# A change to a kernel

A Trainium2 kernel in Tile for eight cores. Each change is traced through the code before it is run; then its result is given, and at the end why.

## The inputs

From the reference program:

~~~python
D_MODEL = 1024
BATCH = 1
SEQ = 256
DEPTH = 2
N_EVEN = (DEPTH + 1) // 2
N_ODD = DEPTH // 2
HEAD_DIM = 64
N_HEADS = D_MODEL // HEAD_DIM
N_KV_HEADS = 4
GROUP = N_HEADS // N_KV_HEADS
Q_WIDTH = N_HEADS * HEAD_DIM
KV_WIDTH = N_KV_HEADS * HEAD_DIM
QKV_WIDTH = Q_WIDTH + 2 * KV_WIDTH
WINDOW = 128
BLOCK = 128
NEG_INF = -1e30
POOL_WINDOWS = (2, 4, 8, 16)
N_POOL_GROUPS = len(POOL_WINDOWS)
POOL_GROUP_DIM = D_MODEL // N_POOL_GROUPS
D_FF = 2816
N_EXPERTS = 8
TOP_K = 2
D_FF_EXPERT = 3584
RMS_EPS = 1e-5
kernel_name = "hybrid_swa_sink_alibi_pool_moe_trunk"
_drawn_inputs = setup_float32
def setup_float32(seed: int = 0) -> dict:
    key = jax.random.key(0)
    ks = jax.random.split(key, 24)
    f32 = jnp.float32
    nrm = lambda k, shape, scale: jax.random.normal(k, shape, f32) * scale
    gain = lambda k, shape: 1.0 + 0.05 * jax.random.normal(k, shape, f32)
    return {
        "x": jax.random.normal(ks[0], (BATCH, SEQ, D_MODEL), f32),
        "attn_norm": gain(ks[1], (N_EVEN, D_MODEL)),
        "attn_w_qkv": nrm(ks[2], (N_EVEN, D_MODEL, QKV_WIDTH), D_MODEL ** -0.5),
        "attn_sinks": nrm(ks[3], (N_EVEN, N_HEADS), 0.5),
        "attn_w_o": nrm(ks[4], (N_EVEN, Q_WIDTH, D_MODEL), Q_WIDTH ** -0.5),
        "ffn_norm": gain(ks[5], (N_EVEN, D_MODEL)),
        "ffn_w_gate": nrm(ks[6], (N_EVEN, D_MODEL, D_FF), D_MODEL ** -0.5),
        "ffn_w_up": nrm(ks[7], (N_EVEN, D_MODEL, D_FF), D_MODEL ** -0.5),
        "ffn_w_down": nrm(ks[8], (N_EVEN, D_FF, D_MODEL), D_FF ** -0.5),
        "pool_norm": gain(ks[9], (N_ODD, D_MODEL)),
        "pool_w": nrm(ks[10], (N_ODD, N_POOL_GROUPS, POOL_GROUP_DIM, POOL_GROUP_DIM), POOL_GROUP_DIM ** -0.5),
        "pool_scale": gain(ks[11], (N_ODD, D_MODEL)),
        "moe_norm": gain(ks[12], (N_ODD, D_MODEL)),
        "moe_w_router": nrm(ks[13], (N_ODD, D_MODEL, N_EXPERTS), D_MODEL ** -0.5),
        "moe_w_gate": nrm(ks[14], (N_ODD, N_EXPERTS, D_MODEL, D_FF_EXPERT), D_MODEL ** -0.5),
        "moe_w_up": nrm(ks[15], (N_ODD, N_EXPERTS, D_MODEL, D_FF_EXPERT), D_MODEL ** -0.5),
        "moe_w_down": nrm(ks[16], (N_ODD, N_EXPERTS, D_FF_EXPERT, D_MODEL), D_FF_EXPERT ** -0.5),
        "final_norm": gain(ks[17], (D_MODEL,)),
    }
def setup_float32(seed=0):
    import zlib
    import numpy as np
    out = dict(_drawn_inputs(seed))
    spreads = {}
    factors = {}
    for name, (base, spread) in spreads.items():
        noise = np.random.default_rng([zlib.crc32(name.encode()), seed]).standard_normal(out[name].shape)
        drawn = base * np.exp(spread * noise) if base else spread * noise
        out[name] = __import__('jax').numpy.asarray(drawn.astype(out[name].dtype))
    for name, factor in factors.items():
        out[name] = (out[name] * factor).astype(out[name].dtype)
    return out
def setup_inputs():
    return {k: jnp.asarray(v).astype(jnp.bfloat16) for k, v in setup_float32(0).items()}
~~~

## The kernel

This version passes the check below.

~~~python
import numpy as np
import ml_dtypes
from concourse import mybir
import concourse.bass as bass
A3 = ("core_a", "core_b", "hbm")
G8 = [list(range(8))]
BF = mybir.dt.bfloat16
F32 = mybir.dt.float32
AF = mybir.ActivationFunctionType
OP = mybir.AluOpType
EPS = 1e-5
C = 128
def input_shard_spec():
    return {
        "attn_sinks": (None, A3),
        "attn_w_o": (None, None, A3),
        "ffn_w_gate": (None, None, A3),
        "ffn_w_up": (None, None, A3),
        "ffn_w_down": (None, A3, None),
        "moe_w_gate": (None, A3, None, None),
        "moe_w_up": (None, A3, None, None),
        "moe_w_down": (None, A3, None, None),
    }
def _tables():
    q = np.arange(128)[:, None]
    key = np.arange(256)[None, :]
    dist = np.zeros((128, 2, 256), np.float32)
    for b in range(2):
        d = b * 128 + q - key
        dist[:, b, :] = np.where((d >= 0) & (d < 128), d, 1e33)
    slopes = np.exp2(-8.0 * np.arange(1, 17) / 16).astype(np.float32)
    core = np.zeros((8, 128, 2 + 8 + 256), np.float32)
    for r in range(8):
        core[r, :, 0:2] = -slopes[2 * r : 2 * r + 2]
        core[r, :, 2 + r] = 1.0
        tok = np.arange(32) + 32 * r
        for k in range(8):
            w = (2, 4, 8, 16)[k // 2]
            core[r, :, 10 + k * 32 : 10 + (k + 1) * 32] = 1.0 / np.minimum(tok + 1, w)
    bf = np.zeros((128, 3, 128), np.float32)
    bf[:, 0, :] = np.eye(128)
    bf[:, 1, :] = np.triu(np.ones((128, 128)), 1)
    bf[:, 2, :] = np.arange(128)[None, :]
    return dist.reshape(128, 512), core, bf.astype(ml_dtypes.bfloat16)
def kernel(tc, ins, outs):
    nc = tc.nc
    pid = nc.sync.partition_id()
    t_dist, t_core, t_bf = _tables()
    d_dist = nc.inline_tensor(t_dist, name="t_dist")
    d_core = nc.inline_tensor(t_core, name="t_core")
    d_bf = nc.inline_tensor(t_bf, name="t_bf")
    seq = []
    def exchange(dst, src, **kw):
        seq.append(0)
        with tc.collective(replica_groups=G8, shared_outs=[dst], sems=1, stream=f"e{len(seq)}") as cc:
            (r,) = cc.sems
            inc = cc.remote_dma_broadcast_einops(dst, src, remote_sem=r, **kw)
            cc.wait_inc(r, inc, acquire=[dst])
    with tc.sbuf_pool(name="keep", bufs=1) as kp, tc.psum_pool(name="ps", bufs=1) as pp:
        wg = kp.tile([128, 8, 3584], BF, name="wg")
        wu = kp.tile([128, 8, 3584], BF, name="wu")
        cbf = kp.tile([128, 3, 128], BF, name="cbf")
        core = kp.tile([128, 266], F32, name="core")
        gain = kp.tile([128, 48], F32, name="gain")
        eps = kp.tile([128, 1], F32, name="eps")
        onesb = kp.tile([128, 128], BF, name="onesb")
        x3T = kp.tile([128, 8, 32], F32, name="x3T")
        ident = cbf[:, 0, :]
        def ps(tag, shape, dt, name):
            return pp.tile(shape, dt, tag=tag, name=name)
        with tc.sbuf_pool(name="front", bufs=1) as fp:
            x_sb = fp.tile([128, 2, 1024], BF, name="x_sb", tag="T1")
            xv = ins["x"][0, :, :].rearrange("(t p) f -> p t f", p=128)
            for t in range(2):
                nc.sync.dma_start(out=x_sb[:, t, :], in_=xv[:, t, :])
            nc.gpsimd.dma_start(out=cbf[:], in_=d_bf[:, :, :])
            wqkv = fp.tile([128, 8, 320], BF, name="wqkv", tag="W6")
            wv_ = ins["attn_w_qkv"][0, :, :].rearrange("(k p) c -> p k c", p=128)
            nc.sync.dma_start(out=wqkv[:, :, 0:128], in_=wv_[:, :, bass.ds(pid * 128, 128)])
            kcol = (pid // 2) * 64
            nc.sync.dma_start(out=wqkv[:, :, 128:192], in_=wv_[:, :, bass.ds(kcol + 1024, 64)])
            nc.sync.dma_start(out=wqkv[:, :, 256:320], in_=wv_[:, :, bass.ds(kcol + 1280, 64)])
            g_raw = fp.tile([48, 128], BF, name="g_raw")
            for i, n in enumerate(["attn_norm", "ffn_norm", "pool_norm", "pool_scale", "moe_norm", "final_norm"]):
                src = ins[n][:] if n == "final_norm" else ins[n][0, :]
                nc.scalar.dma_start(out=g_raw[8 * i : 8 * i + 8, :], in_=src.rearrange("(k p) -> k p", p=128))
            nc.sync.dma_start(out=core[:], in_=d_core[bass.ds(pid, 1), :, :].rearrange("o p c -> (o p) c"))
            dist = fp.tile([128, 512], F32, name="dist")
            nc.gpsimd.dma_start(out=dist[:], in_=d_dist[:, :])
            xo = fp.tile([128, 2, 128], BF, name="xo")
            nc.sync.dma_start(out=xo[:], in_=xv[:, :, bass.ds(pid * 128, 128)])
            sink = fp.tile([128, 2], BF, name="sink")
            nc.gpsimd.dma_start(out=sink[:], in_=ins["attn_sinks"][0:1, :].partition_broadcast(128).rearrange("p o c -> p (o c)") if False else ins["attn_sinks"][0, :].partition_broadcast(128))
            wo = fp.tile([128, 8, 128], BF, name="wo")
            nc.sync.dma_start(out=wo[:], in_=ins["attn_w_o"][0, :, :].rearrange("(k p) c -> p k c", p=128))
            fg = fp.tile([128, 8, 352], BF, name="fg")
            fu = fp.tile([128, 8, 352], BF, name="fu")
            fd = fp.tile([128, 3, 1024], BF, name="fd")
            nc.sync.dma_start(out=fg[:], in_=ins["ffn_w_gate"][0, :, :].rearrange("(k p) c -> p k c", p=128))
            nc.sync.dma_start(out=fu[:], in_=ins["ffn_w_up"][0, :, :].rearrange("(k p) c -> p k c", p=128))
            nc.sync.dma_start(out=fd[:, 0:2, :], in_=ins["ffn_w_down"][0, 0:256, :].rearrange("(k p) c -> p k c", p=128))
            nc.sync.dma_start(out=fd[0:96, 2, :], in_=ins["ffn_w_down"][0, 256:352, :])
            wp = fp.tile([128, 4, 2, 256], BF, name="wp")
            nc.sync.dma_start(out=wp[:], in_=ins["pool_w"][0, :, :, :].rearrange("g (c p) d -> p g c d", p=128))
            wr = fp.tile([128, 8, 8], BF, name="wr")
            nc.gpsimd.dma_start(out=wr[:], in_=ins["moe_w_router"][0, :, :].rearrange("(k p) e -> p k e", p=128))
            mg = ins["moe_w_gate"][0, 0, :, :].rearrange("(k p) c -> p k c", p=128)
            mu = ins["moe_w_up"][0, 0, :, :].rearrange("(k p) c -> p k c", p=128)
            for j in range(7):
                for w, m_ in ((wg, mg), (wu, mu)):
                    for k in range(8):
                        nc.sync.dma_start(out=w[:, k, j * 512 : (j + 1) * 512], in_=m_[:, k, j * 512 : (j + 1) * 512])
            nc.vector.memset(eps[:], EPS)
            nc.vector.memset(onesb[:], 1.0)
            gp = ps("a", [128, 48], BF, "gp")
            nc.tensor.transpose(gp[:], g_raw[:], cbf[0:48, 0, 0:48])
            nc.vector.tensor_copy(out=gain[:], in_=gp[:])
            ssq = fp.tile([128, 2], F32, name="ssq")
            junk = fp.tile([128, 1024], BF, name="junk", tag="u0")
            junk2 = fp.tile([128, 1024], BF, name="junk2", tag="u1")
            nc.scalar.activation(out=junk[:], in_=x_sb[:, 0, :], func=AF.Square, accum_out=ssq[:, 0:1])
            nc.vector.scalar_tensor_tensor(out=junk2[:], in0=x_sb[:, 1, :], scalar=1.0, in1=x_sb[:, 1, :], op0=OP.mult, op1=OP.mult, accum_out=ssq[:, 1:2])
            rs = fp.tile([128, 2], F32, name="rs")
            nc.scalar.activation(out=rs[:], in_=ssq[:], func=AF.Sqrt, scale=1.0 / 1024, bias=eps[:])
            nc.vector.reciprocal(out=rs[:], in_=rs[:])
            xn = fp.tile([128, 2, 1024], BF, name="xn", tag="T2")
            xnT = fp.tile([128, 8, 256], BF, name="xnT", tag="T3")
            for t in range(2):
                nc.vector.tensor_scalar(out=xn[:, t, :], in0=x_sb[:, t, :], scalar1=rs[:, t : t + 1], scalar2=None, op0=OP.mult)
                xp = ps("bc"[t], [128, 8, 128], BF, f"xp{t}")
                for k in range(8):
                    nc.tensor.transpose(xp[:, k, :], xn[:, t, k * 128 : (k + 1) * 128], ident)
                nc.vector.tensor_tensor(out=xnT[:, :, t * 128 : (t + 1) * 128], in0=xp[:], in1=gain[:, 0:8].unsqueeze(2).to_broadcast([128, 8, 128]), op=OP.mult)
            xop = ps("d", [128, 2, 128], BF, "xop")
            for t in range(2):
                nc.tensor.transpose(xop[:, t, :], xo[:, t, :], ident)
            xoT = fp.tile([128, 256], F32, name="xoT")
            nc.scalar.copy(out=xoT[:], in_=xop[:].rearrange("p t c -> p (t c)"))
            nc.vector.tensor_copy(out=wqkv[:, :, 192:256], in_=wqkv[:, :, 128:192])
            qp = ps("e", [128, 256], F32, "qp")
            kpp = ps("f", [128, 256], F32, "kpp")
            vp = ps("g", [128, 2, 64], F32, "vp")
            for k in range(8):
                nc.tensor.matmul(qp[:], lhsT=wqkv[:, k, 0:128], rhs=xnT[:, k, :], start=(k == 0), stop=(k == 7))
            for k in range(8):
                nc.tensor.matmul(kpp[:], lhsT=wqkv[:, k, 128:256], rhs=xnT[:, k, :], start=(k == 0), stop=(k == 7))
            for t in range(2):
                for k in range(8):
                    nc.tensor.matmul(vp[:, t, :], lhsT=xnT[:, k, t * 128 : (t + 1) * 128], rhs=wqkv[:, k, 256:320], start=(k == 0), stop=(k == 7))
            qT = fp.tile([128, 256], BF, name="qT")
            kT = fp.tile([128, 256], BF, name="kT")
            v = fp.tile([128, 2, 64], BF, name="v")
            nc.scalar.activation(out=qT[:], in_=qp[:], func=AF.Copy, scale=0.125)
            nc.vector.tensor_copy(out=kT[:], in_=kpp[:])
            nc.scalar.copy(out=v[:], in_=vp[:])
            sk = fp.tile([128, 2], F32, name="sk")
            nc.vector.tensor_copy(out=sk[:], in_=sink[:])
            m = fp.tile([128, 2, 2], F32, name="m")
            den = fp.tile([128, 2, 2], F32, name="den")
            sd = fp.tile([128, 2, 2], F32, name="sd")
            oT = fp.tile([128, 256], BF, name="oT")
            for hh in range(2):
                lo = 64 * hh
                sp = ps("ab"[hh], [128, 2, 256], F32, f"sp{hh}")
                for b in range(2):
                    nc.tensor.matmul(sp[:, b, :], lhsT=qT[lo : lo + 64, b * 128 : (b + 1) * 128], rhs=kT[lo : lo + 64, :], start=True, stop=True)
                sb = fp.tile([128, 2, 256], F32, name=f"sb{hh}", tag=f"u{hh}")
                nc.vector.scalar_tensor_tensor(out=sb[:].rearrange("p b k -> p (b k)"), in0=dist[:], scalar=core[:, hh : hh + 1], in1=sp[:].rearrange("p b k -> p (b k)"), op0=OP.mult, op1=OP.add)
                nc.vector.tensor_reduce(out=m[:, hh, :], in_=sb[:], axis=mybir.AxisListType.X, op=OP.max)
                nc.vector.tensor_scalar(out=m[:, hh, :], in0=m[:, hh, :], scalar1=sk[:, hh : hh + 1], scalar2=-1.0, op0=OP.max, op1=OP.mult)
                p = fp.tile([128, 2, 256], F32, name=f"p{hh}")
                for b in range(2):
                    nc.scalar.activation(out=p[:, b, :], in_=sb[:, b, :], func=AF.Exp, bias=m[:, hh, b : b + 1], accum_out=den[:, hh, b : b + 1])
                    nc.scalar.activation(out=sd[:, hh, b : b + 1], in_=sk[:, hh : hh + 1], func=AF.Exp, bias=m[:, hh, b : b + 1])
                nc.vector.tensor_tensor(out=den[:, hh, :], in0=den[:, hh, :], in1=sd[:, hh, :], op=OP.add)
                nc.vector.reciprocal(out=den[:, hh, :], in_=den[:, hh, :])
                pb = fp.tile([128, 2, 256], BF, name=f"pb{hh}")
                nc.vector.tensor_tensor(out=pb[:], in0=p[:], in1=den[:, hh, :].unsqueeze(2).to_broadcast([128, 2, 256]), op=OP.mult)
                ptp = ps("cd"[hh], [128, 3, 128], BF, f"ptp{hh}")
                for i, (b, kt) in enumerate([(0, 0), (1, 0), (1, 1)]):
                    nc.tensor.transpose(ptp[:, i, :], pb[:, b, kt * 128 : (kt + 1) * 128], ident)
                pT = fp.tile([128, 3, 128], BF, name=f"pT{hh}")
                nc.vector.tensor_copy(out=pT[:], in_=ptp[:])
                op_ = ps("ef"[hh], [128, 256], F32, f"op{hh}")
                nc.tensor.matmul(op_[lo : lo + 64, 0:128], lhsT=v[:, 0, :], rhs=pT[:, 0, :], start=True, stop=True)
                nc.tensor.matmul(op_[lo : lo + 64, 128:256], lhsT=v[:, 0, :], rhs=pT[:, 1, :], start=True, stop=False)
                nc.tensor.matmul(op_[lo : lo + 64, 128:256], lhsT=v[:, 1, :], rhs=pT[:, 2, :], start=False, stop=True)
                nc.scalar.copy(out=oT[lo : lo + 64, :], in_=op_[lo : lo + 64, :])
            oA = fp.tile([128, 8, 256], BF, name="oA", tag="T1")
            exchange(oA[:], oT[:], repeat="R p f -> S p R f")
            for w in (fg, fu):
                for k in range(8):
                    nc.scalar.activation(out=w[:, k, :], in_=w[:, k, :], func=AF.Copy, scale=gain[:, 8 + k : 9 + k])
            for g in range(4):
                for c in range(2):
                    nc.scalar.activation(out=wp[:, g, c, :], in_=wp[:, g, c, :], func=AF.Copy, scale=gain[:, 16 + 2 * g + c : 17 + 2 * g + c])
            x1p = ps("g", [128, 256], F32, "x1p")
            for r in range(8):
                nc.tensor.matmul(x1p[:], lhsT=wo[:, r, :], rhs=oA[:, r, :], start=(r == 0), stop=(r == 7))
            x1s = fp.tile([128, 256], BF, name="x1s")
            nc.vector.tensor_tensor(out=x1s[:], in0=x1p[:], in1=xoT[:], op=OP.add)
            x1A = fp.tile([128, 8, 256], BF, name="x1A", tag="T2")
            exchange(x1A[:], x1s[:], repeat="R p f -> S p R f")
            sq = fp.tile([128, 8, 256], BF, name="sq", tag="T3")
            nc.vector.tensor_tensor(out=sq[:], in0=x1A[:], in1=x1A[:], op=OP.mult)
            msp = ps("h", [128, 256], F32, "msp")
            gps, ups = [], []
            MS = (128, 128, 96)
            for c in range(3):
                gpt = ps("abc"[c], [128, 256], F32, f"gpt{c}")
                upt = ps("def"[c], [128, 256], F32, f"upt{c}")
                for k in range(8):
                    nc.tensor.matmul(gpt[: MS[c], :], lhsT=fg[:, k, c * 128 : c * 128 + MS[c]], rhs=x1A[:, k, :], start=(k == 0), stop=(k == 7))
                for k in range(8):
                    nc.tensor.matmul(upt[: MS[c], :], lhsT=fu[:, k, c * 128 : c * 128 + MS[c]], rhs=x1A[:, k, :], start=(k == 0), stop=(k == 7))
                if c == 0:
                    for k in range(8):
                        nc.tensor.matmul(msp[:], lhsT=onesb[:], rhs=sq[:, k, :], start=(k == 0), stop=(k == 7))
                gps.append(gpt)
                ups.append(upt)
            rsb = fp.tile([128, 256], F32, name="rsb")
            nc.scalar.activation(out=rsb[:], in_=msp[:], func=AF.Sqrt, scale=1.0 / 1024, bias=eps[:])
            nc.vector.reciprocal(out=rsb[:], in_=rsb[:])
            aT = fp.tile([128, 3, 256], BF, name="aT")
            for c in range(3):
                M = MS[c]
                gs = fp.tile([128, 256], F32, name=f"gs{c}", tag=f"gs{c%2}")
                us = fp.tile([128, 256], F32, name=f"us{c}", tag=f"us{c%2}")
                nc.vector.tensor_tensor(out=gs[:M], in0=gps[c][:M], in1=rsb[:M], op=OP.mult)
                nc.scalar.activation(out=gs[:M], in_=gs[:M], func=AF.Silu)
                nc.vector.tensor_tensor(out=us[:M], in0=ups[c][:M], in1=rsb[:M], op=OP.mult)
                nc.vector.tensor_tensor(out=aT[:M, c, :], in0=gs[:M], in1=us[:M], op=OP.mult)
            ident8 = fp.tile([128, 128], BF, name="ident8")
            nc.vector.tensor_scalar(out=ident8[:], in0=ident, scalar1=0.125, scalar2=None, op0=OP.mult)
            snd = fp.tile([128, 8, 8, 48], BF, name="snd")
            nc.vector.memset(snd[:, 0, :, 0:16], 0.0)
            for kk in range(4):
                dp = ps("gabc"[kk], [128, 2, 256], F32, f"dp{kk}")
                for j in range(2):
                    k = 2 * kk + j
                    nc.tensor.matmul(dp[:, j, :], lhsT=ident8[:], rhs=x1A[:, k, :], start=True, stop=False)
                    for c in range(3):
                        nc.tensor.matmul(dp[:, j, :], lhsT=fd[: MS[c], c, k * 128 : (k + 1) * 128], rhs=aT[: MS[c], c, :], start=False, stop=(c == 2))
                    dst = snd[:, :, k, 16:48]
                    src = dp[:, j, :].rearrange("p (s t) -> p s t", s=8)
                    if j == 0:
                        nc.vector.tensor_copy(out=dst, in_=src)
                    else:
                        nc.scalar.copy(out=dst, in_=src)
                nc.vector.tensor_copy(out=snd[:, 1:8, 2 * kk : 2 * kk + 2, 0:16], in_=snd[:, 0:7, 2 * kk : 2 * kk + 2, 32:48])
            rcv = fp.tile([128, 8, 384], BF, name="rcv", tag="W6")
            exchange(rcv[:], snd[:].rearrange("p s k t -> p s (k t)"), rearrange="R p S f -> S p R f")
            x2p = ps("d", [128, 8, 48], F32, "x2p")
            for r in range(8):
                nc.tensor.matmul(x2p[:].rearrange("p k t -> p (k t)"), lhsT=ident, rhs=rcv[:, r, :], start=(r == 0), stop=(r == 7))
            x2 = fp.tile([128, 8, 48], F32, name="x2")
            nc.vector.tensor_copy(out=x2[:], in_=x2p[:])
            sq2 = fp.tile([128, 8, 48], BF, name="sq2")
            nc.scalar.activation(out=sq2[:], in_=x2p[:], func=AF.Square)
            ms2 = ps("e", [128, 48], F32, "ms2")
            for k in range(8):
                nc.tensor.matmul(ms2[:], lhsT=onesb[:], rhs=sq2[:, k, :], start=(k == 0), stop=(k == 7))
            rs2 = fp.tile([128, 48], F32, name="rs2")
            nc.scalar.activation(out=rs2[:], in_=ms2[:], func=AF.Sqrt, scale=1.0 / 1024, bias=eps[:])
            nc.vector.reciprocal(out=rs2[:], in_=rs2[:])
            h2 = fp.tile([128, 8, 48], F32, name="h2")
            nc.vector.tensor_tensor(out=h2[:], in0=x2[:], in1=rs2[:].unsqueeze(1).to_broadcast([128, 8, 48]), op=OP.mult)
            sw = fp.tile([128, 8, 32], F32, name="sw")
            s2 = fp.tile([128, 8, 48], F32, name="s2")
            s4 = fp.tile([128, 8, 48], F32, name="s4")
            s8 = fp.tile([128, 8, 48], F32, name="s8")
            def add(out, a, b):
                nc.vector.tensor_tensor(out=out, in0=a, in1=b, op=OP.add)
            add(sw[:, 0:2, :], h2[:, 0:2, 16:48], h2[:, 0:2, 15:47])
            add(s2[:, 2:8, 1:48], h2[:, 2:8, 1:48], h2[:, 2:8, 0:47])
            add(sw[:, 2:4, :], s2[:, 2:4, 16:48], s2[:, 2:4, 14:46])
            add(s4[:, 4:8, 3:48], s2[:, 4:8, 3:48], s2[:, 4:8, 1:46])
            add(sw[:, 4:6, :], s4[:, 4:6, 16:48], s4[:, 4:6, 12:44])
            add(s8[:, 6:8, 7:48], s4[:, 6:8, 7:48], s4[:, 6:8, 3:44])
            add(sw[:, 6:8, :], s8[:, 6:8, 16:48], s8[:, 6:8, 8:40])
            nc.vector.tensor_tensor(out=sw[:], in0=sw[:], in1=core[:, 10:266].rearrange("p (k t) -> p k t", k=8), op=OP.mult)
            pT2 = fp.tile([128, 8, 32], BF, name="pT2")
            nc.vector.tensor_tensor(out=pT2[:], in0=sw[:], in1=h2[:, :, 16:48], op=OP.subtract)
            yp = ps("f", [128, 8, 32], F32, "yp")
            for g in range(4):
                for j in range(2):
                    for c in range(2):
                        nc.tensor.matmul(yp[:, 2 * g + j, :], lhsT=wp[:, g, c, j * 128 : (j + 1) * 128], rhs=pT2[:, 2 * g + c, :], start=(c == 0), stop=(c == 1))
            nc.vector.tensor_tensor(out=x3T[:], in0=yp[:], in1=gain[:, 24:32].unsqueeze(2).to_broadcast([128, 8, 32]), op=OP.mult)
            nc.vector.tensor_tensor(out=x3T[:], in0=x3T[:], in1=x2[:, :, 16:48], op=OP.add)
            sq3 = fp.tile([128, 8, 32], BF, name="sq3")
            nc.scalar.activation(out=sq3[:], in_=x3T[:], func=AF.Square)
            ms3 = ps("g", [128, 32], F32, "ms3")
            for k in range(8):
                nc.tensor.matmul(ms3[:], lhsT=onesb[:], rhs=sq3[:, k, :], start=(k == 0), stop=(k == 7))
            rs3 = fp.tile([128, 32], F32, name="rs3")
            nc.scalar.activation(out=rs3[:], in_=ms3[:], func=AF.Sqrt, scale=1.0 / 1024, bias=eps[:])
            nc.vector.reciprocal(out=rs3[:], in_=rs3[:])
            h3 = fp.tile([128, 8, 32], F32, name="h3")
            nc.vector.tensor_tensor(out=h3[:], in0=x3T[:], in1=rs3[:].unsqueeze(1).to_broadcast([128, 8, 32]), op=OP.mult)
            nc.vector.tensor_tensor(out=h3[:], in0=h3[:], in1=gain[:, 32:40].unsqueeze(2).to_broadcast([128, 8, 32]), op=OP.mult)
            h3b = fp.tile([128, 8, 32], BF, name="h3b")
            nc.scalar.copy(out=h3b[:], in_=h3[:])
            wrf = fp.tile([128, 8, 8], F32, name="wrf")
            nc.vector.tensor_copy(out=wrf[:], in_=wr[:])
            lgp = ps("h", [16, 2, 8], F32, "lgp")
            for b in range(2):
                for k in range(8):
                    nc.tensor.matmul(lgp[:, b, :], lhsT=h3[:, k, b * 16 : (b + 1) * 16], rhs=wrf[:, k, :], start=(k == 0), stop=(k == 7))
            lg = fp.tile([16, 2, 8], F32, name="lg")
            nc.vector.tensor_copy(out=lg[:], in_=lgp[:])
            m8 = fp.tile([16, 2, 8], F32, name="m8")
            ex = fp.tile([16, 2, 8], F32, name="ex")
            dsum = fp.tile([16, 2], F32, name="dsum")
            snd2 = fp.tile([16, 2, 1032], BF, name="snd2", tag="T1")
            for b in range(2):
                nc.vector.max(out=m8[:, b, :], in_=lg[:, b, :])
            nc.vector.tensor_tensor(out=ex[:], in0=lg[:], in1=m8[:, :, 0:1].to_broadcast([16, 2, 8]), op=OP.subtract)
            nc.scalar.activation(out=ex[:], in_=ex[:], func=AF.Exp)
            for b in range(2):
                nc.vector.scalar_tensor_tensor(out=ex[:, b, :], in0=lg[:, b, :], scalar=m8[:, b, 1:2], in1=ex[:, b, :], op0=OP.is_ge, op1=OP.mult, accum_out=dsum[:, b : b + 1])
            nc.vector.reciprocal(out=dsum[:], in_=dsum[:])
            nc.vector.tensor_tensor(out=snd2[:, :, 1024:1032], in0=ex[:], in1=dsum[:].unsqueeze(2).to_broadcast([16, 2, 8]), op=OP.mult)
            for b in range(2):
                tp = ps("ab"[b], [16, 8, 128], BF, f"tp{b}")
                for k in range(8):
                    nc.tensor.transpose(tp[:, k, :], h3b[:, k, b * 16 : (b + 1) * 16], ident)
                if b == 0:
                    nc.vector.tensor_copy(out=snd2[:, b, 0:1024], in_=tp[:].rearrange("p k f -> p (k f)"))
                else:
                    nc.scalar.copy(out=snd2[:, b, 0:1024], in_=tp[:].rearrange("p k f -> p (k f)"))
            hA = kp.tile([128, 2, 1032], BF, name="hA")
            exchange(hA[:], snd2[:], repeat="R p b f -> S (R p) b f")
        with tc.sbuf_pool(name="late", bufs=1, reuse_waits="tile") as lp:
            wdt = [lp.tile([128, 8 if i < 3 else 4, 1024], BF, name=f"wd{i}", tag=f"wd{i}") for i in range(4)]
            md = ins["moe_w_down"][0, 0, :, :].rearrange("(k p) c -> p k c", p=128)
            for f in range(28):
                for h in range(2):
                    nc.sync.dma_start(out=wdt[f // 8][:, f % 8, h * 512 : (h + 1) * 512], in_=md[:, f, h * 512 : (h + 1) * 512])
            iota = cbf[:, 2, :]
            tmp = lp.tile([128, 2, 8], F32, name="tmp")
            ce = lp.tile([128, 2], F32, name="ce")
            nc.vector.tensor_tensor(out=tmp[:], in0=hA[:, :, 1024:1032], in1=core[:, 2:10].unsqueeze(1).to_broadcast([128, 2, 8]), op=OP.mult)
            nc.vector.tensor_reduce(out=ce[:], in_=tmp[:], axis=mybir.AxisListType.X, op=OP.add)
            mask = lp.tile([128, 2], F32, name="mask")
            maskb = lp.tile([128, 2], BF, name="maskb")
            nc.vector.tensor_scalar(out=mask[:], in0=ce[:], scalar1=0.0, scalar2=None, op0=OP.is_gt)
            nc.vector.tensor_copy(out=maskb[:], in_=mask[:])
            pos = ps("c", [128, 2], F32, "pos")
            nc.tensor.matmul(pos[:, 0:1], lhsT=cbf[:, 1, :], rhs=maskb[:, 0:1], start=True, stop=True)
            nc.tensor.matmul(pos[:, 1:2], lhsT=cbf[:, 1, :], rhs=maskb[:, 1:2], start=True, stop=False)
            nc.tensor.matmul(pos[:, 1:2], lhsT=onesb[:], rhs=maskb[:, 0:1], start=False, stop=True)
            poss = lp.tile([128, 2], F32, name="poss")
            nc.vector.tensor_copy(out=poss[:], in_=pos[:])
            S = lp.tile([128, 2, C], BF, name="S")
            SW = lp.tile([128, 2, C], BF, name="SW")
            for b in range(2):
                nc.vector.tensor_scalar(out=S[:, b, :], in0=iota[:, 0:C], scalar1=poss[:, b : b + 1], scalar2=mask[:, b : b + 1], op0=OP.is_equal, op1=OP.mult)
            for b in range(2):
                nc.vector.tensor_scalar(out=SW[:, b, :], in0=iota[:, 0:C], scalar1=poss[:, b : b + 1], scalar2=ce[:, b : b + 1], op0=OP.is_equal, op1=OP.mult)
            hT = lp.tile([128, 8, C], BF, name="hT")
            for i in range(2):
                hp = ps("de"[i], [128, 4, C], F32, f"hp{i}")
                for j in range(4):
                    k = 4 * i + j
                    for b in range(2):
                        nc.tensor.matmul(hp[:, j, :], lhsT=hA[:, b, k * 128 : (k + 1) * 128], rhs=S[:, b, :], start=(b == 0), stop=(b == 1))
                if i == 0:
                    nc.vector.tensor_copy(out=hT[:, 0:4, :], in_=hp[:])
                else:
                    nc.scalar.copy(out=hT[:, 4:8, :], in_=hp[:])
            stp = ps("f", [C, 2, 128], BF, "stp")
            for b in range(2):
                nc.tensor.transpose(stp[:, b, :], SW[:, b, :], ident)
            St = lp.tile([C, 8, 2, 16], BF, name="St")
            nc.vector.tensor_copy(out=St[:].rearrange("p s b t -> p b s t"), in_=stp[:].rearrange("p b (s t) -> p b s t", s=8))
            aE = lp.tile([128, 28, C], BF, name="aE")
            for j in range(7):
                gq = ps("gh"[j % 2], [128, 4, C], F32, f"gq{j}")
                uq = ps("ab"[j % 2], [128, 4, C], F32, f"uq{j}")
                for w, o in ((wg, gq), (wu, uq)):
                    for i in range(4):
                        f = 4 * j + i
                        for k in range(8):
                            nc.tensor.matmul(o[:, i, :], lhsT=w[:, k, f * 128 : (f + 1) * 128], rhs=hT[:, k, :], start=(k == 0), stop=(k == 7))
                sil = lp.tile([128, 4, C], F32, name=f"sil{j}", tag=f"sil{j%2}")
                nc.scalar.activation(out=sil[:], in_=gq[:], func=AF.Silu)
                nc.vector.tensor_tensor(out=aE[:, 4 * j : 4 * j + 4, :], in0=sil[:], in1=uq[:], op=OP.mult)
            yps = [ps("cd"[n], [C, 512], F32, f"yps{n}") for n in range(2)]
            for n in range(2):
                for f in range(28):
                    nc.tensor.matmul(yps[n][:], lhsT=aE[:, f, :], rhs=wdt[f // 8][:, f % 8, n * 512 : (n + 1) * 512], start=(f == 0), stop=(f == 27))
            y = lp.tile([C, 1024], BF, name="y")
            nc.vector.tensor_copy(out=y[:, 0:512], in_=yps[0][:])
            nc.scalar.copy(out=y[:, 512:1024], in_=yps[1][:])
            snd3 = lp.tile([128, 8, 8, 32], BF, name="snd3")
            Stf = St[:].rearrange("p s b t -> p (s b t)")
            for kk in range(4):
                zp = ps("efgh"[kk], [128, 2, 256], F32, f"zp{kk}")
                for j in range(2):
                    k = 2 * kk + j
                    nc.tensor.matmul(zp[:, j, :], lhsT=y[:, k * 128 : (k + 1) * 128], rhs=Stf, start=True, stop=True)
                dst = snd3[:, :, 2 * kk : 2 * kk + 2, :].rearrange("p s k t -> p k s t")
                src = zp[:].rearrange("p k (s t) -> p k s t", s=8)
                if kk % 2 == 0:
                    nc.vector.tensor_copy(out=dst, in_=src)
                else:
                    nc.scalar.copy(out=dst, in_=src)
            rcv3 = lp.tile([128, 8, 256], BF, name="rcv3")
            exchange(rcv3[:], snd3[:].rearrange("p s k t -> p s (k t)"), rearrange="R p S f -> S p R f")
            x4p = ps("a", [128, 8, 32], F32, "x4p")
            for r in range(8):
                nc.tensor.matmul(x4p[:].rearrange("p k t -> p (k t)"), lhsT=ident, rhs=rcv3[:, r, :], start=(r == 0), stop=(r == 7))
            x4 = lp.tile([128, 8, 32], F32, name="x4")
            nc.vector.tensor_tensor(out=x4[:], in0=x4p[:], in1=x3T[:], op=OP.add)
            sq4 = lp.tile([128, 8, 32], BF, name="sq4")
            nc.scalar.activation(out=sq4[:], in_=x4[:], func=AF.Square)
            ms4 = ps("b", [128, 32], F32, "ms4")
            for k in range(8):
                nc.tensor.matmul(ms4[:], lhsT=onesb[:], rhs=sq4[:, k, :], start=(k == 0), stop=(k == 7))
            rs4 = lp.tile([128, 32], F32, name="rs4")
            nc.scalar.activation(out=rs4[:], in_=ms4[:], func=AF.Sqrt, scale=1.0 / 1024, bias=eps[:])
            nc.vector.reciprocal(out=rs4[:], in_=rs4[:])
            nc.vector.tensor_tensor(out=x4[:], in0=x4[:], in1=rs4[:].unsqueeze(1).to_broadcast([128, 8, 32]), op=OP.mult)
            o4 = lp.tile([128, 8, 32], BF, name="o4")
            nc.vector.tensor_tensor(out=o4[:], in0=x4[:], in1=gain[:, 40:48].unsqueeze(2).to_broadcast([128, 8, 32]), op=OP.mult)
            otp = ps("c", [32, 8, 128], BF, "otp")
            for k in range(8):
                nc.tensor.transpose(otp[:, k, :], o4[:, k, :], ident)
            os_ = lp.tile([32, 1024], BF, name="os_")
            nc.vector.tensor_copy(out=os_[:, 0:512], in_=otp[:, 0:4, :].rearrange("p k f -> p (k f)"))
            nc.scalar.copy(out=os_[:, 512:1024], in_=otp[:, 4:8, :].rearrange("p k f -> p (k f)"))
            oF = lp.tile([32, 8, 1024], BF, name="oF", tag="wd0")
            exchange(oF[:], os_[:], repeat="R p f -> S p R f")
            nc.sync.dma_start(out=outs[0][0, :, :].rearrange("(r p) f -> p r f", p=32), in_=oF[:])
~~~

## The check

Each version is built for the chip and then run in the instruction-level simulator with its race detector on. The run must end, and the outputs must be finite and agree with the reference within bounds. A version can fail by a data race, a semaphore race, a deadlock, NaN or inf, wrong values, a read of memory that it has not written, or a refusal by the build. The simulator fills memory that was never written with NaN and refuses most reads of bytes that still belong to an earlier tile. Tile gives a tile its slot at its first write; tiles of one tag take their slots in the order in which the code first writes them, while other ready work may be reordered; a deadlock over slots is found when the kernel is built. The race detector takes semaphore waits and drains, with what follows from them, as order. Queue order serves between TensorE's matmuls and transposes, except in the row-tile case below; on another engine it does not order a compute instruction's write after an earlier compute instruction's read, whatever the distance. It also counts as data races, when nothing orders them, two engines on one PSUM bank and 32-partition quadrant, reads included; two matmuls from different row tiles of one tiling mode into one bank and quadrant; and two Pool instructions in which different Q7 cores both read or both write the same 16 partitions, the cores being counted from each operand's start partition. A wait on an engine's compute instruction covers its earlier compute instructions. Most reads of SBUF or PSUM bytes last written under another tensor's name are refused, padding included.

## Change 1, to the kernel above

~~~diff
--- before.py
+++ after.py
@@ -6,10 +6,10 @@
 G8 = [list(range(8))]
 BF = mybir.dt.bfloat16
 F32 = mybir.dt.float32
+I32 = mybir.dt.int32
 AF = mybir.ActivationFunctionType
 OP = mybir.AluOpType
 EPS = 1e-5
-C = 128
 def input_shard_spec():
     return {
         "attn_sinks": (None, A3),
@@ -37,10 +37,10 @@
         for k in range(8):
             w = (2, 4, 8, 16)[k // 2]
             core[r, :, 10 + k * 32 : 10 + (k + 1) * 32] = 1.0 / np.minimum(tok + 1, w)
-    bf = np.zeros((128, 3, 128), np.float32)
+    bf = np.zeros((128, 4, 128), np.float32)
     bf[:, 0, :] = np.eye(128)
     bf[:, 1, :] = np.triu(np.ones((128, 128)), 1)
-    bf[:, 2, :] = np.arange(128)[None, :]
+    bf[:, 2:4, :] = np.arange(256).reshape(1, 2, 128)
     return dist.reshape(128, 512), core, bf.astype(ml_dtypes.bfloat16)
 def kernel(tc, ins, outs):
     nc = tc.nc
@@ -59,7 +59,7 @@
     with tc.sbuf_pool(name="keep", bufs=1) as kp, tc.psum_pool(name="ps", bufs=1) as pp:
         wg = kp.tile([128, 8, 3584], BF, name="wg")
         wu = kp.tile([128, 8, 3584], BF, name="wu")
-        cbf = kp.tile([128, 3, 128], BF, name="cbf")
+        cbf = kp.tile([128, 4, 128], BF, name="cbf")
         core = kp.tile([128, 266], F32, name="core")
         gain = kp.tile([128, 48], F32, name="gain")
         eps = kp.tile([128, 1], F32, name="eps")
@@ -334,87 +334,137 @@
         with tc.sbuf_pool(name="late", bufs=1, reuse_waits="tile") as lp:
             wdt = [lp.tile([128, 8 if i < 3 else 4, 1024], BF, name=f"wd{i}", tag=f"wd{i}") for i in range(4)]
             md = ins["moe_w_down"][0, 0, :, :].rearrange("(k p) c -> p k c", p=128)
-            for f in range(28):
-                for h in range(2):
-                    nc.sync.dma_start(out=wdt[f // 8][:, f % 8, h * 512 : (h + 1) * 512], in_=md[:, f, h * 512 : (h + 1) * 512])
-            iota = cbf[:, 2, :]
+            for h in range(4):
+                for f in range(0, 28, 2):
+                    nc.sync.dma_start(out=wdt[f // 8][:, f % 8 : f % 8 + 2, h * 256 : (h + 1) * 256], in_=md[:, f : f + 2, h * 256 : (h + 1) * 256])
+            iota = cbf[:, 2:4, :].rearrange("p a c -> p (a c)")
             tmp = lp.tile([128, 2, 8], F32, name="tmp")
             ce = lp.tile([128, 2], F32, name="ce")
             nc.vector.tensor_tensor(out=tmp[:], in0=hA[:, :, 1024:1032], in1=core[:, 2:10].unsqueeze(1).to_broadcast([128, 2, 8]), op=OP.mult)
             nc.vector.tensor_reduce(out=ce[:], in_=tmp[:], axis=mybir.AxisListType.X, op=OP.add)
             mask = lp.tile([128, 2], F32, name="mask")
             maskb = lp.tile([128, 2], BF, name="maskb")
+            nc.vector.tensor_scalar(out=maskb[:], in0=ce[:], scalar1=0.0, scalar2=None, op0=OP.is_gt)
             nc.vector.tensor_scalar(out=mask[:], in0=ce[:], scalar1=0.0, scalar2=None, op0=OP.is_gt)
-            nc.vector.tensor_copy(out=maskb[:], in_=mask[:])
-            pos = ps("c", [128, 2], F32, "pos")
+            pos = ps("c", [128, 3], F32, "pos")
+            nc.tensor.matmul(pos[:, 2:3], lhsT=onesb[:], rhs=maskb[:, 0:1], start=True, stop=False)
+            nc.tensor.matmul(pos[:, 2:3], lhsT=onesb[:], rhs=maskb[:, 1:2], start=False, stop=True)
             nc.tensor.matmul(pos[:, 0:1], lhsT=cbf[:, 1, :], rhs=maskb[:, 0:1], start=True, stop=True)
             nc.tensor.matmul(pos[:, 1:2], lhsT=cbf[:, 1, :], rhs=maskb[:, 1:2], start=True, stop=False)
             nc.tensor.matmul(pos[:, 1:2], lhsT=onesb[:], rhs=maskb[:, 0:1], start=False, stop=True)
-            poss = lp.tile([128, 2], F32, name="poss")
+            cnt = lp.tile([128, 2], I32, name="cnt")
+            nc.vector.tensor_scalar(out=cnt[:, 0:1], in0=pos[:, 2:3], scalar1=1.0, scalar2=None, op0=OP.max)
+            poss = lp.tile([128, 3], F32, name="poss")
             nc.vector.tensor_copy(out=poss[:], in_=pos[:])
-            S = lp.tile([128, 2, C], BF, name="S")
-            SW = lp.tile([128, 2, C], BF, name="SW")
-            for b in range(2):
-                nc.vector.tensor_scalar(out=S[:, b, :], in0=iota[:, 0:C], scalar1=poss[:, b : b + 1], scalar2=mask[:, b : b + 1], op0=OP.is_equal, op1=OP.mult)
-            for b in range(2):
-                nc.vector.tensor_scalar(out=SW[:, b, :], in0=iota[:, 0:C], scalar1=poss[:, b : b + 1], scalar2=ce[:, b : b + 1], op0=OP.is_equal, op1=OP.mult)
-            hT = lp.tile([128, 8, C], BF, name="hT")
+            S = lp.tile([128, 2, 256], BF, name="S")
+            SW = lp.tile([128, 2, 256], BF, name="SW")
+            for b in range(2):
+                nc.vector.tensor_scalar(out=S[:, b, :], in0=iota, scalar1=poss[:, b : b + 1], scalar2=mask[:, b : b + 1], op0=OP.is_equal, op1=OP.mult)
+            nc.vector.tensor_scalar(out=cnt[:, 1:2], in0=poss[:, 2:3], scalar1=128.5, scalar2=255.0, op0=OP.is_gt, op1=OP.mult)
+            nE = nc.values_load(cnt[0:1, 0:1], engines=[nc.tensor.engine, nc.scalar.engine, nc.vector.engine], min_val=1, max_val=256)
+            nH = nc.values_load(cnt[0:1, 1:2], engines=[nc.tensor.engine], min_val=0, max_val=255)
+            pr, pr2 = nc.tensor.shape_register(0), nc.tensor.shape_register(1)
+            ar, vr = nc.scalar.shape_register(0), nc.vector.shape_register(0)
+            nc.tensor.move_shape([pr], [[(1, nE)]])
+            nc.tensor.move_shape([pr2], [[(1, nH + 1)]])
+            nc.scalar.move_shape([ar], [[(1, nE), (256, 2)]])
+            nc.vector.move_shape([vr], [[(1, nE), (256, 2)]])
+            def mm(o, lhsT, rhs, reg, **kw):
+                nc.tensor.matmul(o.shape_from_register(reg), lhsT=lhsT, rhs=rhs.shape_from_register(reg), **kw)
+            hT = lp.tile([128, 8, 256], BF, name="hT")
+            for i in range(4):
+                hp = ps("defg"[i], [128, 2, 256], F32, f"hp{i}")
+                for j in range(2):
+                    k = 2 * i + j
+                    for b in range(2):
+                        mm(hp[:, j, :], hA[:, b, k * 128 : (k + 1) * 128], S[:, b, :], pr, start=(b == 0), stop=(b == 1))
+                if i % 2 == 0:
+                    nc.vector.tensor_copy(out=hT[:, 2 * i : 2 * i + 2, :].shape_from_register(vr), in_=hp[:].shape_from_register(vr))
+                else:
+                    nc.scalar.activation(out=hT[:, 2 * i : 2 * i + 2, :].shape_from_register(ar), in_=hp[:].shape_from_register(ar), func=AF.Copy)
+            for b in range(2):
+                nc.vector.tensor_scalar(out=SW[:, b, :], in0=iota, scalar1=poss[:, b : b + 1], scalar2=ce[:, b : b + 1], op0=OP.is_equal, op1=OP.mult)
+            aE = lp.tile([128, 28, 256], BF, name="aE")
+            St = lp.tile([128, 2, 8, 2, 16], BF, name="St")
+            gqs = [ps("ab"[i], [128, 2, 256], F32, f"gq{i}") for i in range(2)]
+            uqs = [ps("ch"[i], [128, 2, 256], F32, f"uq{i}") for i in range(2)]
+            sils = [lp.tile([128, 2, 256], F32, name=f"sil{i}") for i in range(2)]
             for i in range(2):
-                hp = ps("de"[i], [128, 4, C], F32, f"hp{i}")
-                for j in range(4):
-                    k = 4 * i + j
-                    for b in range(2):
-                        nc.tensor.matmul(hp[:, j, :], lhsT=hA[:, b, k * 128 : (k + 1) * 128], rhs=S[:, b, :], start=(b == 0), stop=(b == 1))
-                if i == 0:
-                    nc.vector.tensor_copy(out=hT[:, 0:4, :], in_=hp[:])
-                else:
-                    nc.scalar.copy(out=hT[:, 4:8, :], in_=hp[:])
-            stp = ps("f", [C, 2, 128], BF, "stp")
-            for b in range(2):
-                nc.tensor.transpose(stp[:, b, :], SW[:, b, :], ident)
-            St = lp.tile([C, 8, 2, 16], BF, name="St")
-            nc.vector.tensor_copy(out=St[:].rearrange("p s b t -> p b s t"), in_=stp[:].rearrange("p b (s t) -> p b s t", s=8))
-            aE = lp.tile([128, 28, C], BF, name="aE")
-            for j in range(7):
-                gq = ps("gh"[j % 2], [128, 4, C], F32, f"gq{j}")
-                uq = ps("ab"[j % 2], [128, 4, C], F32, f"uq{j}")
+                nc.vector.memset(uqs[i][:], 0.0)
+                nc.gpsimd.memset(sils[i][:], 0.0)
+            for j in range(14):
+                gq, uq, sil = gqs[j % 2], uqs[j % 2], sils[j % 2]
                 for w, o in ((wg, gq), (wu, uq)):
-                    for i in range(4):
-                        f = 4 * j + i
+                    for i in range(2):
+                        f = 2 * j + i
                         for k in range(8):
-                            nc.tensor.matmul(o[:, i, :], lhsT=w[:, k, f * 128 : (f + 1) * 128], rhs=hT[:, k, :], start=(k == 0), stop=(k == 7))
-                sil = lp.tile([128, 4, C], F32, name=f"sil{j}", tag=f"sil{j%2}")
-                nc.scalar.activation(out=sil[:], in_=gq[:], func=AF.Silu)
-                nc.vector.tensor_tensor(out=aE[:, 4 * j : 4 * j + 4, :], in0=sil[:], in1=uq[:], op=OP.mult)
-            yps = [ps("cd"[n], [C, 512], F32, f"yps{n}") for n in range(2)]
-            for n in range(2):
-                for f in range(28):
-                    nc.tensor.matmul(yps[n][:], lhsT=aE[:, f, :], rhs=wdt[f // 8][:, f % 8, n * 512 : (n + 1) * 512], start=(f == 0), stop=(f == 27))
-            y = lp.tile([C, 1024], BF, name="y")
-            nc.vector.tensor_copy(out=y[:, 0:512], in_=yps[0][:])
-            nc.scalar.copy(out=y[:, 512:1024], in_=yps[1][:])
-            snd3 = lp.tile([128, 8, 8, 32], BF, name="snd3")
-            Stf = St[:].rearrange("p s b t -> p (s b t)")
-            for kk in range(4):
-                zp = ps("efgh"[kk], [128, 2, 256], F32, f"zp{kk}")
-                for j in range(2):
-                    k = 2 * kk + j
-                    nc.tensor.matmul(zp[:, j, :], lhsT=y[:, k * 128 : (k + 1) * 128], rhs=Stf, start=True, stop=True)
-                dst = snd3[:, :, 2 * kk : 2 * kk + 2, :].rearrange("p s k t -> p k s t")
-                src = zp[:].rearrange("p k (s t) -> p k s t", s=8)
-                if kk % 2 == 0:
-                    nc.vector.tensor_copy(out=dst, in_=src)
-                else:
-                    nc.scalar.copy(out=dst, in_=src)
-            rcv3 = lp.tile([128, 8, 256], BF, name="rcv3")
-            exchange(rcv3[:], snd3[:].rearrange("p s k t -> p s (k t)"), rearrange="R p S f -> S p R f")
-            x4p = ps("a", [128, 8, 32], F32, "x4p")
-            for r in range(8):
-                nc.tensor.matmul(x4p[:].rearrange("p k t -> p (k t)"), lhsT=ident, rhs=rcv3[:, r, :], start=(r == 0), stop=(r == 7))
+                            mm(o[:, i, :], w[:, k, f * 128 : (f + 1) * 128], hT[:, k, :], pr, start=(k == 0), stop=(k == 7))
+                nc.scalar.activation(out=sil[:].shape_from_register(ar), in_=gq[:].shape_from_register(ar), func=AF.Silu)
+                nc.vector.tensor_tensor(out=aE[:, 2 * j : 2 * j + 2, :], in0=sil[:], in1=uq[:], op=OP.mult)
+                if j == 1:
+                    stp = ps("d", [128, 2, 2, 128], BF, "stp")
+                    for h in range(2):
+                        for b in range(2):
+                            nc.tensor.transpose(stp[:, h, b, :], SW[:, b, h * 128 : (h + 1) * 128], ident)
+                        nc.vector.tensor_copy(out=St[:, h, :, :, :].rearrange("p s b t -> p b s t"), in_=stp[:, h, :, :].rearrange("p b (s t) -> p b s t", s=8))
+            yT = wg[:, :, 0:256]
+            y = wg[:, :, 512:768]
+            snd3 = wu[:, :, 0:256]
+            rcv3 = wu[:, :, 512:768]
+            nc.gpsimd.memset(yT, 0.0)
+            def down(q):
+                yp_ = ps("ef"[q % 2], [128, 2, 256], F32, f"ytp{q}")
+                for j in range(2):
+                    k = 2 * q + j
+                    for f in range(28):
+                        mm(yp_[:, j, :], wdt[f // 8][:, f % 8, k * 128 : (k + 1) * 128], aE[:, f, :], pr, start=(f == 0), stop=(f == 27))
+                    if j == 0 and q > 0:
+                        turn(q - 1)
+                return yp_
+            vr2 = nc.vector.shape_register(1)
+            nc.vector.move_shape([vr2], [[(1, nE), (3584, 2)]])
+            def evict(q, yp_):
+                nc.vector.tensor_copy(out=yT[:, 2 * q : 2 * q + 2, :].shape_from_register(vr2), in_=yp_[:].shape_from_register(vr))
+            def turn(q):
+                tpp = ps("gh"[q % 2], [128, 2, 2, 128], BF, f"tpp{q}")
+                for j in range(2):
+                    for h in range(2):
+                        nc.tensor.transpose(tpp[:, j, h, :], yT[:, 2 * q + j, h * 128 : (h + 1) * 128], ident)
+                dst = y[:, 2 * q : 2 * q + 2, :].rearrange("p k (h c) -> p k h c", h=2)
+                nc.vector.tensor_copy(out=dst[:, :, 0, :], in_=tpp[:, :, 0, :])
+                nc.scalar.copy(out=dst[:, :, 1, :], in_=tpp[:, :, 1, :])
+            def scatter(q):
+                zp = ps("ab"[q % 2], [128, 2, 256], F32, f"zp{q}")
+                for j in range(2):
+                    k = 2 * q + j
+                    nc.tensor.matmul(zp[:, j, :], lhsT=y[:, k, 0:128], rhs=St[:, 0, :, :, :].rearrange("p s b t -> p (s b t)"), start=True, stop=False)
+                    mm(zp[:, j, :], y[:, k, 128:256], St[:, 1, :, :, :].rearrange("p s b t -> p (s b t)"), pr2, start=False, stop=True)
+                    dst = snd3[:, :, k * 32 : (k + 1) * 32]
+                    src = zp[:, j, :].rearrange("p (s t) -> p s t", s=8)
+                    if j == 0:
+                        nc.vector.tensor_copy(out=dst, in_=src)
+                    else:
+                        nc.scalar.copy(out=dst, in_=src)
+            def send(h):
+                exchange(rcv3[:, :, h * 128 : (h + 1) * 128], snd3[:, :, h * 128 : (h + 1) * 128], rearrange="R p S f -> S p R f")
+            for q in range(4):
+                yp_ = down(q)
+                if q > 0:
+                    scatter(q - 1)
+                evict(q, yp_)
+                if q == 2:
+                    send(0)
+            turn(3)
+            scatter(3)
+            send(1)
+            x4p = [ps("cd"[h], [128, 4, 32], F32, f"x4p{h}") for h in range(2)]
             x4 = lp.tile([128, 8, 32], F32, name="x4")
-            nc.vector.tensor_tensor(out=x4[:], in0=x4p[:], in1=x3T[:], op=OP.add)
             sq4 = lp.tile([128, 8, 32], BF, name="sq4")
-            nc.scalar.activation(out=sq4[:], in_=x4[:], func=AF.Square)
+            for h in range(2):
+                for r in range(8):
+                    nc.tensor.matmul(x4p[h][:].rearrange("p k t -> p (k t)"), lhsT=ident, rhs=rcv3[:, r, h * 128 : (h + 1) * 128], start=(r == 0), stop=(r == 7))
+                nc.vector.tensor_tensor(out=x4[:, 4 * h : 4 * h + 4, :], in0=x4p[h][:], in1=x3T[:, 4 * h : 4 * h + 4, :], op=OP.add)
+                nc.scalar.activation(out=sq4[:, 4 * h : 4 * h + 4, :], in_=x4[:, 4 * h : 4 * h + 4, :], func=AF.Square)
             ms4 = ps("b", [128, 32], F32, "ms4")
             for k in range(8):
                 nc.tensor.matmul(ms4[:], lhsT=onesb[:], rhs=sq4[:, k, :], start=(k == 0), stop=(k == 7))
@@ -424,12 +474,12 @@
             nc.vector.tensor_tensor(out=x4[:], in0=x4[:], in1=rs4[:].unsqueeze(1).to_broadcast([128, 8, 32]), op=OP.mult)
             o4 = lp.tile([128, 8, 32], BF, name="o4")
             nc.vector.tensor_tensor(out=o4[:], in0=x4[:], in1=gain[:, 40:48].unsqueeze(2).to_broadcast([128, 8, 32]), op=OP.mult)
-            otp = ps("c", [32, 8, 128], BF, "otp")
+            otp = ps("e", [32, 8, 128], BF, "otp")
             for k in range(8):
                 nc.tensor.transpose(otp[:, k, :], o4[:, k, :], ident)
             os_ = lp.tile([32, 1024], BF, name="os_")
             nc.vector.tensor_copy(out=os_[:, 0:512], in_=otp[:, 0:4, :].rearrange("p k f -> p (k f)"))
             nc.scalar.copy(out=os_[:, 512:1024], in_=otp[:, 4:8, :].rearrange("p k f -> p (k f)"))
-            oF = lp.tile([32, 8, 1024], BF, name="oF", tag="wd0")
-            exchange(oF[:], os_[:], repeat="R p f -> S p R f")
-            nc.sync.dma_start(out=outs[0][0, :, :].rearrange("(r p) f -> p r f", p=32), in_=oF[:])
+            oF = wg[0:32, :, 1024:2048]
+            exchange(oF, os_[:], repeat="R p f -> S p R f")
+            nc.sync.dma_start(out=outs[0][0, :, :].rearrange("(r p) f -> p r f", p=32), in_=oF)
~~~

### Trace

1. Hunks in order.
 - `I32` is added and the constant `C` goes.
 - The `bf` table and `cbf` grow to four rows, with rows 2 and 3 holding 0..255.
 - `wdt` loads are recut to two f rows by 256 columns.
 - `iota` becomes 256 wide. `maskb` comes straight from `ce`.
 - `pos` gains a count column in tag c. `cnt`, `nE`, `nH` and the shape registers are new.
 - `S`, `SW`, `hT`, `aE` go to 256 slots.
 - `hp` uses d,e,f,g; `gqs` a,b; `uqs` c,h; `stp` d.
 - The down projection now yields `yT`, using ytp e,f, tpp g,h and zp a,b.
 - `yT`, `y`, `oF` lie in `wg`; `snd3`, `rcv3` lie in `wu`.
 - The exchange is split in two. `x4p` is split over c,d; `otp` moves to e.

2. Is a use of `C` left behind? `iota[:, 0:C]`, `S`, `hT`, `stp`, `y` and `yps` are all replaced in the hunk, and `C` occurs nowhere before the late pool. The table is [128,4,128], `cbf` has the same shape, and 255 is exact in bf16.

3. Weight loads. f runs 0, 2, …, 26. f=0 gives wd0 rows 0:2, f=14 gives wd1 rows 6:8, f=26 gives wd3 rows 2:4 of its 4. Four values of h cover 1024 columns, so every byte that `down` reads is loaded.

4. Count and positions. The `pos[:, 2:3]` group opens and closes before `pos[:, 0:1]` starts, and that before `pos[:, 1:2]`. The Trainium skill's PSUM page says a first matmul clears the written bits of the whole bank but no data, so finished columns survive. The all-ones matmul puts the token count on every partition. `cnt` column 0 is max(count,1), and column 1 is 0 or 255. With 256 tokens, nE lies in 1..256 and nH+1 is 1 or 256. Both columns of `cnt` are written before their `values_load`. VectorE reads one PSUM operand and writes int32 to SBUF, which is legal.

5. Gather. `hp` columns 0:nE are written under `pr`. The register `vr` or `ar` then reads [2 rows of step 256, nE] and writes the same columns of `hT`. Take nE=64: `hT[:, k, 64:256]` is never written. Is it read? Its only reader is `mm(o[:, i, :], w..., hT[:, k, :], pr, ...)`, limited to 64 columns, so no.

6. Gate and up, j=0. `gq` gets nE columns per row, and ScalarE reads only those through `ar`. `nc.vector.tensor_tensor(out=aE[...], in0=sil[:], in1=uq[:]...)` reads all 256. Who wrote 64:256? `nc.vector.memset(uqs[i][:], 0.0)` and `nc.gpsimd.memset(sils[i][:], 0.0)` did, under those same tile names. The start flag clears bits, not the zeros. At j=2 and j=13 the same two tiles are reused; the reuse is a dependency inside one tile, which Tile orders by semaphore. Pool touches only SBUF here. Its two memsets both start at partition 0, so each core owns the same partitions in both.

7. `stp` in tag d follows `hp0`, which is read out before j=1. Four 128x128 bf16 transposes fill 1024 bytes. While VectorE reads h=0, may TensorE transpose h=1 in the same bank? Tile serializes two engines on one bank within a tensor. `St[slot, h, s, b, t]` receives token (s,b,t), matching `S (R p)` in `hA`.

8. `yT`. `nc.gpsimd.memset(yT, 0.0)` overwrites `wg[:, :, 0:256]`, which the gate matmuls of f=0 and f=1 read; it is a slice of the same tile, so the write waits on those reads. `evict` writes nE columns with row step 3584 (the true row of `wg`, and within 16 bits) from `yp_` with row step 256. Both name 2·nE elements. Columns nE:256 stay zero. `turn` transposes all 256, all written under `wg`.

9. Order of the loop.
 - q=0: down(0), evict(0).
 - q=1: down(1) with turn(0) after its j=0, then scatter(0), evict(1).
 - q=2: turn(1) inside, scatter(1), evict(2), send(0).
 - q=3: turn(2), scatter(2), evict(3).
 - Then turn(3), scatter(3), send(1).

 Every turn follows its evict and every scatter its turn. send(0) ships columns 0:128, meaning k=0..3 from q=0 and 1, which are done by then.

10. Scatter. The first matmul starts and covers 256 columns; the second adds under `pr2`. If the count is at most 128 it adds one column, with `y[:, k, 128:256]` zero, so it changes nothing. If more, all 256 columns are added. Eviction of j=0 against the matmuls of j=1 is one tile in one bank, again serialized. VectorE and ScalarE reading one `tpp` bank are likewise within one tensor.

11. Tag cycles, by first write.
 - a: tp0, gq0, zp0, zp2. b: tp1, gq1, zp1, zp3, ms4.
 - c: pos, uq0, x4p0. d: hp0, stp, x4p1.
 - e: hp1, ytp0, ytp2, otp. f: hp2, ytp1, ytp3.
 - g: hp3, tpp0, tpp2. h: lgp, uq1, tpp1, tpp3.

 Each predecessor's last reader stands earlier in the code than the successor's first write. No cycle appears.

12. Remote writes into live weights. Could a fast peer write `rcv3` in `wu[:, :, 512:768]` while this core still runs the f=4 or f=5 up matmuls? `exchange` names the slice in `shared_outs=[dst]`, and a collective has ready signals for which its peers wait, tied to earlier accesses of that destination. `oF` in `wg[0:32, :, 1024:2048]` is covered in the same way. The code that accepts a sliced destination is not printed. `snd3` 0:256 and `rcv3` 512:768 do not overlap.

13. Space in bytes, padded to 32.
 - Keep: 114688 + 1024 + 1088 + 192 + 32 + 256 + 1024 + 4128 = 122432.
 - Late: weights 57344; small tiles 224; S and SW 2048; hT 4096; aE 14336; St 1024; sil 4096; x4 1024; sq4 512; rs4 128; o4 512; os_ 2048; together 87392.
 - Total 209824, against about 208 KiB. It fits.
 - Front grows only by 256 through `cbf`, and comes to about 86200 beside keep, near 208640. It fits as well.

14. Shape registers. `pr`, `pr2` are on TensorE, `ar` on ScalarE, `vr`, `vr2` on VectorE. Each is set once, before its first use in code order, and never rewritten. Whether the scheduler tracks a use against `move_shape` is not printed, and the Trainium skill does not say. Whichever way the pairs are ordered, input and output walk alike.

15. Tail. `x4p[h]` sums `rcv3[:, r, h*128:(h+1)*128]`, i.e. k=4h..4h+3 by 32, added to the matching `x3T` rows. `ms4` reads all eight rows of `sq4`, both halves written.

16. Weighing. No fault was found on printed lines. What remains is unseen machinery: register-shaped operands and sliced shared outputs. The riskiest new access is the full-width read of `sil` and `uq` past nE, closed by the two memsets; next is `rcv3` inside `wu`, closed by `shared_outs=[dst]`. The forecast is a pass.

Verdict before the run: it passes the check (chance of passing: 77 in 100).

### Result

The version passed the check.

## Why change 1 passed

A near version read memory that it had not written, or went out of bounds:

~~~text
concourse.bass_interp.WorkerFailure: Worker process crashed during simulation: 1 (exit code 1), 2 (exit code 1), 3 (exit code 1), 4 (exit code 1), 5 (exit code 1), 6 (exit code 1), 7 (exit code 1), 8 (exit code 1)
Worker 1 raised RuntimeError: Attempt to read data for sbuf tensor sil2_1013 (id: 101) accessed memory that's potentially conflicting with
- sil0_929 (line 399, id: 99)
(The other workers' errors are in this exception's `raised`, and on stderr.)
~~~

From that version to this one:

~~~diff
--- before.py
+++ after.py
@@ -387,9 +387,12 @@
             aE = lp.tile([128, 28, 256], BF, name="aE")
             St = lp.tile([128, 2, 8, 2, 16], BF, name="St")
+            gqs = [ps("ab"[i], [128, 2, 256], F32, f"gq{i}") for i in range(2)]
+            uqs = [ps("ch"[i], [128, 2, 256], F32, f"uq{i}") for i in range(2)]
+            sils = [lp.tile([128, 2, 256], F32, name=f"sil{i}") for i in range(2)]
+            for i in range(2):
+                nc.vector.memset(uqs[i][:], 0.0)
+                nc.gpsimd.memset(sils[i][:], 0.0)
             for j in range(14):
-                gq = ps("ab"[j % 2], [128, 2, 256], F32, f"gq{j}")
-                uq = ps("ch"[j % 2], [128, 2, 256], F32, f"uq{j}")
-                if j < 2:
-                    nc.vector.memset(uq[:], 0.0)
+                gq, uq, sil = gqs[j % 2], uqs[j % 2], sils[j % 2]
                 for w, o in ((wg, gq), (wu, uq)):
                     for i in range(2):
@@ -397,7 +400,4 @@
                         for k in range(8):
                             mm(o[:, i, :], w[:, k, f * 128 : (f + 1) * 128], hT[:, k, :], pr, start=(k == 0), stop=(k == 7))
-                sil = lp.tile([128, 2, 256], F32, name=f"sil{j}", tag=f"sil{j%2}")
-                if j < 2:
-                    nc.gpsimd.memset(sil[:], 0.0)
                 nc.scalar.activation(out=sil[:].shape_from_register(ar), in_=gq[:].shape_from_register(ar), func=AF.Silu)
                 nc.vector.tensor_tensor(out=aE[:, 2 * j : 2 * j + 2, :], in0=sil[:], in1=uq[:], op=OP.mult)
~~~

The tightest place is `nc.vector.tensor_tensor(out=aE[:, 2 * j : 2 * j + 2, :], in0=sil[:], in1=uq[:], op=OP.mult)`. It reads 256 columns per row, while ScalarE wrote `sil`, and TensorE wrote `uq`, only in the nE columns that `ar` and `pr` give.

The near version made a new `sil` tile on each trip, with tags sil0 and sil1, and zeroed it only under `if j < 2:`. At j=2, `sil2` took the slot that `sil0` had held, received nE columns, and was read across 256. The message names that pair: a read of `sil2_1013` against `sil0_929`. The rule is the check's own, borne out by the message: most reads of bytes last written under another tensor's name are refused.

Here `sils` and `gqs`/`uqs` are created once, and `gq, uq, sil = gqs[j % 2], uqs[j % 2], sils[j % 2]` reuses them, so the zeros from `nc.gpsimd.memset(sils[i][:], 0.0)` and `nc.vector.memset(uqs[i][:], 0.0)` stay under the same names for all 14 trips. The near version's `uq2` had the same gap; it is not named in the message, so that is likely but not run. What stale columns would do on a chip is not run; the later matmuls read only nE columns of `aE`.

The trace in hindsight. The forecast was right. Step 6 decided it: it asked who wrote columns 64:256 and closed it with both memsets "under those same tile names", carrying this to j=2 and j=13.

Step 14 is false in "input and output walk alike": `evict` walks its output by `vr2`, row step 3584, and its input by `vr`, row step 256, two separately set registers.

Step 12 rested on unprinted code for a sliced shared destination, and step 14 on the unseen tracking of `move_shape`; the pass shows only that neither did harm in this build and the simulator. The sums in step 13 hold: 122432 + 87392 = 209824, below about 208 KiB. Step 13 is false in "Front grows only by 256 through `cbf`": `cbf` is a tile of `kp`, so `keep` grows by 256, which its sum already counts, and the front pool does not grow.

To carry over. When a write is cut to a register-held length but a later reader still spans the whole tile, check that the remaining bytes were written under the same tile on every loop trip, not only when the slot was first used.
